# A change to a kernel

A Trainium2 kernel in raw Bass. Each change is traced through the code before it is run; then its result is given, and at the end why.

## The inputs

From the reference program:

~~~python
D_MODEL = 1024
BATCH = 1
SEQ = 512
DEPTH = 2
DEC_BATCH = 1
DEC_SEQ = 64
PAST_LEN = 256
CHUNK = 64
WINDOW = 128
WIN_CHUNKS = WINDOW // CHUNK
HEAD_DIM = 64
N_Q_HEADS = 8
N_KV_HEADS = 2
Q_PER_KV = N_Q_HEADS // N_KV_HEADS
ATT_WIDTH = N_Q_HEADS * HEAD_DIM
KV_WIDTH = N_KV_HEADS * HEAD_DIM
ROPE_THETA = 10000.0
GM_GROUPS = 4
GM_CH = 128
GM_WIDTH = GM_GROUPS * GM_CH
GM_CHUNK = 128
D_MIX = ATT_WIDTH + GM_WIDTH
D_IN = ATT_WIDTH + 2 * KV_WIDTH + 2 * GM_WIDTH
N_EXPERTS = 16
N_EXPERT_GROUPS = 4
EXPERTS_PER_GROUP = N_EXPERTS // N_EXPERT_GROUPS
TOP_K = 2
D_EXPERT = 512
ALPHA = (2 * DEPTH) ** 0.25
BETA = (8 * DEPTH) ** -0.25
LN_EPS = 1e-5
NEG_INF = -1e30
kernel_name = "hymba_swa_sink_gmlp_grouped_moe_stream_step"
_drawn_inputs = setup_inputs
def setup_inputs(seed: int = 0) -> dict:
    key = jax.random.key(seed)
    ks = jax.random.split(key, 24)
    f32 = jnp.float32
    n = lambda k, s: jax.random.normal(k, s, f32)
    cache_len = min(WINDOW, PAST_LEN)
    col_scale = jnp.concatenate([
        jnp.ones((ATT_WIDTH + KV_WIDTH,), f32), jnp.full((KV_WIDTH,), BETA, f32),
        jnp.full((GM_WIDTH,), BETA, f32), jnp.ones((GM_WIDTH,), f32)])
    return {
        "x_prompt": n(ks[0], (BATCH, SEQ, D_MODEL)),
        "x_sample": n(ks[1], (DEC_BATCH, DEC_SEQ, D_MODEL)),
        "cache_k": n(ks[2], (DEPTH, DEC_BATCH, cache_len, N_KV_HEADS, HEAD_DIM)),
        "cache_v": n(ks[3], (DEPTH, DEC_BATCH, cache_len, N_KV_HEADS, HEAD_DIM)),
        "w_in": n(ks[4], (DEPTH, D_MODEL, D_IN)) * (D_MODEL ** -0.5) * col_scale,
        "sinks": 0.5 * n(ks[5], (DEPTH, N_Q_HEADS)),
        "gm_ln_g": 1.0 + 0.02 * n(ks[6], (DEPTH, GM_GROUPS, GM_CH)),
        "gm_ln_b": 0.02 * n(ks[7], (DEPTH, GM_GROUPS, GM_CH)),
        "gm_ws": n(ks[8], (DEPTH, GM_GROUPS, GM_CHUNK, GM_CHUNK)) * (0.5 * GM_CHUNK ** -0.5),
        "gm_bs": 1.0 + 0.1 * n(ks[9], (DEPTH, GM_GROUPS, GM_CHUNK)),
        "out_norm_a": 1.0 + 0.02 * n(ks[10], (DEPTH, ATT_WIDTH)),
        "out_norm_b": 1.0 + 0.02 * n(ks[11], (DEPTH, GM_WIDTH)),
        "w_o": n(ks[12], (DEPTH, D_MIX, D_MODEL)) * (D_MIX ** -0.5) * BETA,
        "ln1_g": 1.0 + 0.02 * n(ks[13], (DEPTH, D_MODEL)),
        "ln1_b": 0.02 * n(ks[14], (DEPTH, D_MODEL)),
        "w_router": n(ks[15], (D_MODEL, N_EXPERTS)) * (D_MODEL ** -0.5),
        "router_bias": 0.01 * n(ks[16], (N_EXPERTS,)),
        "w_gate": n(ks[17], (DEPTH, N_EXPERTS, D_MODEL, D_EXPERT)) * (D_MODEL ** -0.5),
        "w_up": n(ks[18], (DEPTH, N_EXPERTS, D_MODEL, D_EXPERT)) * (D_MODEL ** -0.5) * BETA,
        "w_down": n(ks[19], (DEPTH, N_EXPERTS, D_EXPERT, D_MODEL)) * (D_EXPERT ** -0.5) * BETA,
        "ln2_g": 1.0 + 0.02 * n(ks[20], (DEPTH, D_MODEL)),
        "ln2_b": 0.02 * n(ks[21], (DEPTH, D_MODEL)),
    }
def setup_inputs(seed=0):
    import zlib
    import numpy as np
    out = dict(_drawn_inputs(seed))
    spreads = {}
    factors = {'sinks': 8.0, 'gm_ln_g': 7.362, 'gm_ln_b': 7.668, 'out_norm_a': 5.17, 'out_norm_b': 11.878}
    for name, (base, spread) in spreads.items():
        noise = np.random.default_rng([zlib.crc32(name.encode()), seed]).standard_normal(out[name].shape)
        drawn = base * np.exp(spread * noise) if base else spread * noise
        out[name] = __import__('jax').numpy.asarray(drawn.astype(out[name].dtype))
    for name, factor in factors.items():
        out[name] = (out[name] * factor).astype(out[name].dtype)
    return out
~~~

## The kernel

This version passes the check below. Parts that the changes do not touch are left out, as marked.

~~~python
from contextlib import ExitStack
import numpy as np
import concourse.bass as bass
from concourse import mybir
F32 = mybir.dt.float32
F32R = mybir.dt.float32r
I32 = mybir.dt.int32
BF16 = mybir.dt.bfloat16
U32 = mybir.dt.uint32
ALU = mybir.AluOpType
ACT = mybir.ActivationFunctionType
AX = mybir.AxisListType.X
P = 128
D = 1024
KT_N = D // P
SEQ, DEC, PAST = 512, 64, 256
DEPTH = 2
NT = 5
ROWS = NT * P
HALF = 512
NE = 16
# ... lines 22 to 38 left out
RB = 4
RX = 6
SO_MOE = UNITS_PROJ + UNITS_WO
# ... lines 42 to 47 stand in the diff
    def fill(name, bank):
        at[name] = (bank, count[bank], 0)
        count[bank] += 1
    for t in range(NT):
        for h in range(2):
            fill(("xt", t, h), "EF"[h])
# ... lines 54 to 81 left out
    for t in range(3, NT + 3):
# ... lines 83 to 101 left out
        if t < NT + 2:
            for h in range(2):
                fill(("mt", t - 2, h), "EF"[h])
        for h in range(2):
            fill(("rt", t - 3, h), "CD"[h])
    fill(("logit", NT - 1), "H")
    fill("rank", "H")
    for e in (0, 1, 2):
        fill(("index", e), "G")
    for name, bank in ((("xe", 0), "E"), (("xe", 1), "F"), ("gate", "A"), ("up", "B"), ("down0", "C"),
# ... lines 112 to 117 stand in the diff
          ln2_g, ln2_b, c_rope, c_mask, c_ident, c_router, c_ints, c_nowhere,
          y_prompt, y_sample, k_prompt, v_prompt, k_sample, v_sample, gmv_sample):
    FILL, NFILL = fill_plan()
    ctx = ExitStack()
    with ctx:
        def sb(name, shape, dt=F32):
            return ctx.enter_context(nc.sbuf_tensor(name, shape, dt))
        def sem(name):
            return ctx.enter_context(nc.semaphore(name))
        def over(base, name, shape, dt=F32, at=0):
            return nc.alloc_sbuf_tensor_at(name, shape, dt, offset=base + at)
# ... lines 129 to 132 left out
        base_t = nc.sbuf_base
        arena_t = sb("arena_t", [P, 2 * KT_N * ROWS])
        base_m = nc.sbuf_base
        arena_m = sb("arena_m", [P, NT * (3 * HALF + 256)])
        table = sb("table", [P, 4, HALF])
        rope = sb("rope", [P, NT, 2, 64])
        ident = sb("ident", [P, P])[:, :]
        small = sb("small", [P, 416])
# ... lines 141 to 146 stand in the diff
        mixed_upper = over(base_t, "mixed_upper", [P, 2, HALF], at=36864)
        keys_hi = over(base_t, "keys_hi", [P, 7 * P], F32R)
        keys_lo = over(base_t, "keys_lo", [P, 7 * P], F32R, at=3584)
# ... lines 150 to 157 left out
        h_hi = over(base_t, "h_hi", [P, 4, 2 * P], F32R)
        h_lo = over(base_t, "h_lo", [P, 4, 2 * P], F32R, at=4096)
        raw_far = over(base_t, "raw_far", [P, RX - RB, 4, HALF], at=8192)
        xe_hi = over(base_t, "xe_hi", [P, KT_N, 2 * P], F32R, at=24576)
        xe_lo = over(base_t, "xe_lo", [P, KT_N, 2 * P], F32R, at=32768)
# ... lines 163 to 166 left out
        QB = 4 * NT * HALF
# ... lines 168 to 183 left out
        y_first = over(base_t, "y_first", [P, NT - 1, D], at=8192)
        y_first_last = over(base_m, "y_first_last", [P, D])
        y_second = over(base_m, "y_second", [P, NT, D], at=8 * HALF)
        before, ones, iota = consts[:, 0:P], consts[:, P:2 * P], consts[:, 2 * P:3 * P]
# ... lines 188 to 191 left out
        at = [0]
        def sm(*shape):
            n = int(np.prod(shape))
            at[0] += n
            v = small[:, at[0] - n:at[0]]
            if len(shape) == 2:
                return v.rearrange("p (a b) -> p a b", a=shape[0])
            return v
        sink, bs, rbias, eps = sm(8), sm(4), sm(NE), sm(1)
        top, ntop, den, rden = sm(2, 8), sm(2, 8), sm(2, 8), sm(2, 8)
        sink_top, esink = sm(2, 8), sm(2, 8)
# ... lines 203 to 209 stand in the diff
        stats = shared[:, 0:24].rearrange("p (t h b) -> p t h b", t=2, h=2)
        logits = shared[:, 24:24 + NT * NE]
        spare = ws.rearrange("p g n -> p (g n)")
# ... lines 213 to 216 left out
        offset, spread_cols = spare[:, 408:408 + NE], spare[:, 424:424 + 4 * NE]
        def rcols(k, n, name):
            return over(base_m, name, [P, n], at=3 * QB + 320 * k)
        score, sel, in_group, sel2, pick1, pick2, rcol = (
            rcols(k, NT * NE, n) for k, n in enumerate(("score", "sel", "in_group", "sel2", "pick1", "pick2", "rcol")))
        group8, best1, group_left, best8, best2, left16 = (
            over(base_m, f"last_{k}", [P, 16], at=3 * QB + 4224 + 64 * k)[:, 0:n] for k, n in enumerate((8, 8, 8, 8, 8, 16)))
        work = over(base_m, "work_wide", [P, 6 * NT * NG], at=3 * QB + 4608)
        r20 = [over(base_m, f"r20_{k}", [P, NT * NG], at=3 * QB + 2880 + 96 * k) for k in range(4)]
        r5 = [over(base_m, f"r5_{k}", [P, NT], at=3 * QB + 3840 + 32 * k) for k in range(7)]
        local = over(base_m, "local", [P, 2 * NT], at=2 * QB + 8 * D)
# ... lines 228 to 233 stand in the diff
        parts = sb("parts", [P, 2 * NT, 4], BF16)
        cur_src = sb("cur_src", [P, ON_CHIP], I32)
        ov_pair, ov_src = sb("ov_pair", [P, 2], I32), sb("ov_src", [P, 1], I32)
# ... lines 237 to 242 stand in the diff
        raw_in = [sem(f"raw_in{i}") for i in range(RX)]
        hi_done = sem("hi_done")
        lo_done = sem("lo_done")
        half_used = sem("half_used")
        x0_in, x1_in, x_in, boot = sem("x0_in"), sem("x1_in"), sem("x_in"), sem("boot")
        go = sem("go")
        held_pool, held_act, held_dve, held_pe, held_sp = (sem("held_" + n) for n in ("pool", "act", "dve", "pe", "sp"))
        x_ready = sem("x_ready")
        layer_in = sem("layer_in")
        ws_in, mask_in, consts_in = sem("ws_in"), sem("mask_in"), sem("consts_in")
        hi_x, hi_m, hi_e, hi_h = sem("hi_x"), sem("hi_m"), sem("hi_e"), sem("hi_h")
        upper_out, joined = sem("upper_out"), sem("joined")
        q_done, k_done = sem("q_done"), sem("k_done")
        vn_done = sem("vn_done")
        hi_k, hi_q, tril_done = sem("hi_k"), sem("hi_q"), sem("tril_done")
        top_done, exp_done = sem("top_done"), sem("exp_done")
        norm_done = sem("norm_done")
        kv_out = sem("kv_out")
        ln1_g_in, ln1_b_in, table2_in = sem("ln1_g_in"), sem("ln1_b_in"), sem("table2_in")
        gm_var_done, gm_sd_done, rms_done, var1_done, sd1_done = (
            sem(n) for n in ("gm_var_done", "gm_sd_done", "rms_done", "var1_done", "sd1_done"))
        mean_done, square_done, sd2_done = (sem(n) for n in ("mean_done", "square_done", "sd2_done"))
        scaled = sem("scaled")
        x1_ready, x1_out = sem("x1_ready"), sem("x1_out")
        ln1_t_in, gained_done, logit_done = sem("ln1_t_in"), sem("gained_done"), sem("logit_done")
        tables_done = sem("tables_done")
        score_done, pick_done, slot_done = sem("score_done"), sem("pick_done"), sem("slot_done")
        slots_init, slots_out, idx_in = sem("slots_init"), sem("slots_out"), sem("idx_in")
        in_slot_done, rows_zero = sem("in_slot_done"), sem("rows_zero")
        cur_done = sem("cur_done")
        rows_in = [sem("rows_in0"), sem("rows_in1")]
        out_sent = [sem("out_sent0"), sem("out_sent1")]
        out_free = [sem("out_free0"), sem("out_free1")]
# ... lines 276 to 281 stand in the diff
        HALVES = UNITS // 2
        def nth(name, l, i=0, c=0):
            b, base, stride = FILL[name]
            return l * NFILL[b] + (i * stride if stride else 0) + (base + c + 1)
        def wait_filled(eng, name, l, i=0, c=0):
            eng.wait_ge(filled[FILL[name][0]], nth(name, l, i, c))
        def wait_free(eng, name, l, i=0, c=0):
            eng.wait_ge(freed[FILL[name][0]], nth(name, l, i, c))
        def wait_read(eng, name, l, i=0, c=0):
            eng.wait_ge(freed[FILL[name][0]], nth(name, l, i, c) + 1)
        def bank_of(name):
            return bank[FILL[name][0]]
        def done(ins, name):
            ins.then_inc(filled[FILL[name][0]], 1)
        def read(ins, name):
            ins.then_inc(freed[FILL[name][0]], 1)
# ... lines 298 to 314 left out
        def wait_place(sp, l, s, i=0):
            back = RB if RB <= s < SO_MOE + RB else RX
            sp.wait_ge(lo_done, unit_no(l, s, i) + 1 + RX - back)
# ... lines 318 to 337 left out
        def split_lo(dve, l, s, i=0):
            dve.wait_ge(hi_done, unit_no(l, s, i) + 1)
            n = width(s)
            dve.tensor_tensor(w_lo[:, s % RB, :, 0:n], raw_unit(s)[:, :, 0:n],
                              w_hi[:, s % RB, :, 0:n].bitcast(F32), ALU.subtract).then_inc(lo_done, 1)
        def wait_unit(pe, l, s, i=0):
            pe.wait_ge(lo_done, unit_no(l, s, i) + 1 + RX)
        def hi_out(act, name, l, dst, s, i=0, c=0):
            wait_filled(act, name, l, i, c)
            act.activation(dst, bank_of(name)[:, :].rearrange("p (k n) -> p k n", k=4), ACT.Copy).then_inc(s, 1)
        def lo_out(dve, name, l, lo, hi, s, value, i=0):
            dve.wait_ge(s, value)
            read(dve.tensor_tensor(lo, bank_of(name)[:, :].rearrange("p (k n) -> p k n", k=4), hi.bitcast(F32),
                                   ALU.subtract), name)
        def t_cols(buf, h, c):
            return buf[:, 4 * h:4 * h + 4, c * P:(c + 1) * P]
        PE_STEPS, ACT_STEPS, DVE_STEPS = 7, 11, 12
        def overflow(eng, l, past, body, apart, close=None, begin=None, otherwise=None):
            eng.wait_ge(slot_done, l + 1)
            eng.sem_inc(apart, 1)
            most = eng.value_load(count_max[0:1, 0:1], min_val=0, max_val=ROWS)
            with eng.If(most > P):
                if begin is not None:
                    begin()
                ran0 = eng.snap(past, min_val=0, max_val=DEPTH * OVB)
                with eng.Fori(0, NE) as e:
                    with eng.Fori(1, BLOCKS) as b:
                        body(e, b, ran0 + e * (BLOCKS - 1) + b - 1)
                if close is not None:
                    close(ran0 + OVB)
                eng.reg_add(past, past, OVB)
            if otherwise is not None:
                with eng.Else():
                    otherwise()
        def new_past(eng):
            past = eng.alloc_register("past")
# ... lines 374 to 376 left out
        def _(sp):
# ... lines 378 to 395 left out
            def down(l, s, e, i=0):
# ... lines 397 to 406 left out
            past = new_past(sp)
            with sp.Fori(0, DEPTH) as l:
# ... lines 409 to 416 left out
                sp.wait_ge(filled["F"], nth(("pt", NT - 1, 3), l))
                sp.sem_inc(held_sp, 1)
# ... lines 419 to 425 left out
                def block_units(e, b, ran):
                    srcs = [w[l, e, k * HALF:(k + 1) * HALF, :] for w in (w_gate, w_up) for k in range(2)]
                    srcs += [w_down[l, e, :, c * HALF:(c + 1) * HALF] for c in range(2)]
                    for n, src in enumerate(srcs):
                        sp.wait_ge(ov_dve, ran * DVE_STEPS + (1, 4, 5, 6, 7, 10)[n])
                        sp.dma_start(raw[:, n % RB, :, :], src.rearrange("(t p) n -> p t n", p=P)).then_inc(ov_unit, 16)
                def units_used(ran):
                    sp.wait_ge(ov_unit, ran * (16 * 6))
                    sp.sem_inc(held_sp, 1)
                    sp.wait_ge(ov_dve, ran * DVE_STEPS)
                    sp.sem_inc(held_sp, 1)
                    sp.wait_ge(ov_sent, ran * 16)
                    sp.sem_inc(held_sp, 1)
                overflow(sp, l, past, block_units, held_sp, units_used)
                with sp.If(l < DEPTH - 1):
# ... lines 441 to 459 stand in the diff
                    sp.dma_start(y_prompt[0, t * P:(t + 1) * P, :], x[:, t, :]).then_inc(stores, 16)
                else:
                    sp.dma_start(y_sample[0], x[0:DEC, 4, :]).then_inc(stores, 16)
            sp.wait_ge(stores, 16 * NT)
        @block.gpsimd
        def _(pool):
            def hold(s, v):
                pool.wait_ge(s, v)
                pool.sem_inc(held_pool, 1)
            pool.memset(eps, EPS).then_inc(go, 1)
# ... lines 470 to 475 stand in the diff
            pool.sem_inc(x_ready, 1)
            for dst, src in ((rope[:, :, :, :], c_rope.rearrange("(t p) c n -> p t c n", p=P)), (ints[:, :, :], c_ints),
                             (wrt[:, :, :], w_router.rearrange("(k p) e -> p k e", p=P)),
                             (rbias, router_bias.partition_broadcast(P))):
                pool.dma_start(dst, src).then_inc(boot, 16)
            hold(x_in, 16 * 2)
            pool.sem_inc(x_ready, NT - 2)
            for s in range(2):
                pool.sem_inc(out_free[s], 1)
            past = new_past(pool)
            with pool.Fori(0, DEPTH) as l:
# ... lines 487 to 502 left out
                hold(ws_in, 48 * l + 48)
                pool.affine_select(out=ws[:, :, :], in_=ws[:, :, :], compare_op=ALU.is_ge, fill=0.0, base=0,
                                   pattern=[[0, 4], [-1, P]], channel_multiplier=1).then_inc(tril_done, 1)
                hold(k_done, NT * l + NT)
                for dst, src in ((k_prompt[l, 0], kv[:, 3, 0:P]), (v_prompt[l, 0], kv[:, 3, P:256]),
                                 (k_sample[l, 0], kv[0:DEC, 4, 0:P]), (v_sample[l, 0], kv[0:DEC, 4, P:256])):
# ... lines 509 to 514 stand in the diff
                for t in range(NT):
                    hold(x1_ready, NT * l + t + 1)
                    pool.dma_start(x1_dram[t * P:(t + 1) * P, :], x[:, t, :]).then_inc(x1_out, 16)
                    if t == 0:
                        hold(filled["D"], nth(("s", NT - 1, 3), l))
                        pool.dma_start(consts[:, :], c_router).then_inc(consts_in, 16)
                        hold(consts_in, 16 * l + 16)
# ... lines 522 to 525 left out
                        pool.tensor_scalar(iota_far[:, :], iota, -float(OOB), None, ALU.add).then_inc(tables_done, 1)
                pool.dma_start(table[:, 0:2, :], ln2_g[l].rearrange("(a c) -> a c", a=2).partition_broadcast(P)).then_inc(table2_in, 16)
                pool.dma_start(table[:, 2:4, :], ln2_b[l].rearrange("(a c) -> a c", a=2).partition_broadcast(P)).then_inc(table2_in, 16)
# ... lines 529 to 534 left out
                def scatter(e):
                    pool.indirect_dma_start(
                        out=y2_dram, out_offset=bass.IndirectOffsetOnAxis(ap=idx[:, e, 0:1].bitcast(U32), axis=0),
                        in_=expert_out[:, e % 2, :], in_offset=None,
                        bounds_check=2 * ROWS - 1, oob_is_err=False).then_inc(out_sent[e % 2], 16)
# ... lines 540 to 547 left out
                hold(slots_init, 16 * l + 16)
                hold(slot_done, l + 1)
                for c in range(2 * NT):
                    pool.indirect_dma_start(
                        out=slot_dram, out_offset=bass.IndirectOffsetOnAxis(ap=slots[:, c:c + 1].bitcast(U32), axis=0),
                        in_=ints[:, c, :], in_offset=None, bounds_check=NSLOT - 1, oob_is_err=False) \
                        .then_inc(slots_out, 16)
# ... lines 555 to 561 stand in the diff
                def send(e):
# ... lines 563 to 574 stand in the diff
                    pool.indirect_dma_start(
                        out=rows[:, 0, :], out_offset=None, in_=x1_dram,
                        in_offset=bass.IndirectOffsetOnAxis(ap=ov_src[:, 0:1].bitcast(U32), axis=0),
                        bounds_check=ROWS - 1, oob_is_err=False).then_inc(ov_rows, 16)
                    hold(ov_act, ran * ACT_STEPS + 11)
                    hold(ov_dve, ran * DVE_STEPS + 12)
                    pool.indirect_dma_start(
                        out=y2_dram, out_offset=bass.IndirectOffsetOnAxis(ap=ov_pair[:, 0:1].bitcast(U32), axis=0),
# ... lines 583 to 586 left out
            pool.wait_ge(kv_out, 16 * 5 * DEPTH)
        @block.scalar
        def _(act):
            act.wait_ge(go, 1)
            past = new_past(act)
            def pair_hi(name, l, dst, s):
                wait_filled(act, name, l)
                act.activation(dst, bank_of(name)[:, :].rearrange("p (k n) -> p k n", k=4)[:, :, 0:DEC], ACT.Copy).then_inc(s, 1)
            def upper_rows(name, l, dst, n=HALF):
                wait_filled(act, name, l)
                act.activation(dst[0:DEC, 0:n], bank_of(name)[DEC:P, 0:n], ACT.Copy).then_inc(upper_out, 1)
# ... lines 598 to 604 left out
            for t in range(NT):
                rows_hi_x(0, t)
                if t == 0:
                    split_hi(act, 0, 0)
                    act.wait_ge(raw_in[1], 16)
                    act.sem_inc(held_act, 1)
                    act.dma_start(x[:, 1, :], x_prompt[0, P:2 * P, :]).then_inc(x1_in, 16)
                    act.dma_start(x[:, 2:4, :], x_prompt[0, 2 * P:SEQ, :].rearrange("(t p) d -> p t d", p=P)).then_inc(x_in, 16)
# ... lines 613 to 616 left out
            with act.Fori(0, DEPTH) as l:
# ... lines 618 to 769 left out
                def expert_rows_out(i, c):
                    act.wait_ge(out_free[c % 2], l * (NE // 2) + i + (c // 2 + 1))
                    act.sem_inc(held_act, 1)
                    for h in range(2):
                        wait_filled(act, f"down{h}", l, i, c)
                        read(act.activation(expert_out[:, c % 2, h * HALF:(h + 1) * HALF], bank_of(f"down{h}")[:, :], ACT.Copy),
                             f"down{h}")
# ... lines 777 to 803 left out
                def block_act(e, b, ran):
                    def hi(dst, src, after):
                        act.wait_ge(ov_pe, ran * PE_STEPS + after)
                        act.activation(dst, src, ACT.Copy).then_inc(ov_act, 1)
                    def unit_hi(n):
                        act.wait_ge(ov_unit, 16 * (ran * 6 + n + 1))
                        act.activation(w_hi[:, n % RB, :, :], raw[:, n % RB, :, :], ACT.Copy).then_inc(ov_act, 1)
# ... lines 811 to 814 left out
                    act.wait_ge(ov_pe, ran * PE_STEPS + 3)
                    act.activation(act_gate[:, 0, :], bank["A"][:, :], ACT.Silu).then_inc(ov_act, 1)
                    hi(h_hi[:, :, 0:P], bank["G"][:, :].rearrange("p (k n) -> p k n", k=4), 5)
                    for n in (4, 5):
                        unit_hi(n)
# ... lines 820 to 825 stand in the diff
                    else:
                        wait_half(act, l, UNITS - RB + s)
# ... lines 828 to 850 stand in the diff
                        act.wait_ge(mean_done, NT * l + t + 1)
                        act.activation(y_second[:, t, :], x[:, t, :], ACT.Square, bias=mv[:, t, 0:1],
                                       accum_out=mv[:, t, 1:2]).then_inc(square_done, 1)
                        act.drain()
                        act.activation(sd[:, t:t + 1], mv[:, t, 1:2], ACT.Sqrt, scale=1.0 / D, bias=eps).then_inc(sd2_done, 1)
# ... lines 856 to 866 left out
        def _(dve):
            dve.sem_inc(lo_done, RX)
            past = new_past(dve)
            def heads(ap, n):
                return ap.rearrange("p (h c d) -> p h c d", h=n, c=2)
            def rotate(psum, n, t, dst, name):
# ... lines 873 to 879 left out
                last = dve.tensor_tensor(dst4[:, :, 1, :], src[:, :, 0, :], sin[:, 1, :].unsqueeze(1).to_broadcast([P, n, 32]), ALU.mult)
# ... lines 881 to 896 left out
            def join(l, g):
                n = width(2 * g)
                part = bank_of(("proj", g, NT - 1))[0:DEC, 0:n]
# ... lines 900 to 920 left out
            with dve.Fori(0, DEPTH) as l:
# ... lines 922 to 931 left out
                for c in range(4 * NT):
                    ins = dve.bn_aggr(gm_var[:, c, :], gm_stats[:, c, :])
# ... lines 934 to 1349 left out
                def block_dve(e, b, ran):
                    def lo(dst, src, hi, after):
                        dve.wait_ge(ov_act, ran * ACT_STEPS + after)
                        dve.tensor_tensor(dst, src, hi.bitcast(F32), ALU.subtract).then_inc(ov_dve, 1)
                    def unit_lo(n, after):
                        lo(w_lo[:, n % RB, :, :], raw[:, n % RB, :, :], w_hi[:, n % RB, :, :], after)
                    dve.wait_ge(ov_idx, 16 * (ran + 1))
                    dve.tensor_copy(ov_src[:, :], ov_pair[:, 1:2]).then_inc(ov_dve, 1)
# ... lines 1358 to 1361 left out
                    dve.wait_ge(ov_act, ran * ACT_STEPS + 7)
                    dve.wait_ge(ov_pe, ran * PE_STEPS + 4)
                    dve.tensor_tensor(hidden[:, 0, :], act_gate[:, 0, :], bank["B"][:, :], ALU.mult).then_inc(ov_dve, 1)
                    lo(h_lo[:, :, 0:P], bank["G"][:, :].rearrange("p (k n) -> p k n", k=4), h_hi[:, :, 0:P], 8)
                    for n in (4, 5):
# ... lines 1367 to 1373 stand in the diff
                                                    op0=ALU.mult, op1=ALU.add, **sums)
                def add_first(t):
                    dve.wait_ge(scaled, NT * l + t + 1)
                    dve.sem_inc(held_dve, 1)
                    dve.wait_ge(y_first_in[t], 16 * l + 16)
                    dve.sem_inc(held_dve, 1)
                    add_output(t, 0, y_first[:, t, :] if t < 4 else y_first_last[:, :])
# ... lines 1381 to 1413 stand in the diff
                        if more and t:
                            rows_lo_x(l + 1, t - 1)
# ... lines 1416 to 1422 stand in the diff
                    tail(False)
        @block.tensor
        def _(pe):
# ... lines 1426 to 1428 left out
            pe.sem_inc(held_pe, 1)
            def turn(name, l, srcs, i=0, c=0):
                wait_free(pe, name, l, i, c)
                for k, src in enumerate(srcs):
                    ins = pe.transpose(bank_of(name)[:, k * P:(k + 1) * P], src, ident)
                done(ins, name)
            def product(name, a_hi, a_lo, units, n, last=None, then=None):
# ... lines 1436 to 1438 left out
                for m, (slot, k, j) in enumerate(steps):
                    for b, (a, w) in enumerate(passes):
                        ins = pe.matmul(out, a[:, k, 0:P], w[:, slot, j, 0:n], start=(m == b == 0),
                                        stop=(m == len(steps) - 1 and b == len(passes) - 1))
                    if last is not None and m == 3:
                        ins.then_inc(half_used, 1)
# ... lines 1445 to 1447 left out
            def projection(l, g, t):
# ... lines 1449 to 1455 left out
                product(("proj", g, t), hi, lo, [(2 * g % RB, 0), ((2 * g + 1) % RB, 4)], width(2 * g),
                        last=True if t == NT - 1 else None, then=second)
            def turn_rows(l, t):
                pe.wait_ge(x_ready, NT * l + (t + 1))
                for h in range(2):
                    turn(("xt", t, h), l, [x[:, t, (4 * h + k) * P:(4 * h + k + 1) * P] for k in range(4)])
# ... lines 1462 to 1476 stand in the diff
            head(0)
            pe.wait_ge(boot, 16 * 4)
            pe.sem_inc(held_pe, 1)
            with pe.Fori(0, DEPTH) as l:
# ... lines 1481 to 1492 left out
                def values(t, j):
# ... lines 1494 to 1496 left out
                    for a in range(2):
# ... lines 1498 to 1505 left out
                        for b in range(0 if t else 1, 2):
                            ins = pe.matmul(bank_of(("o", t))[:, h * 64:(h + 1) * 64], probs_t[:, j % 2, 2 * a + b, :], v[b],
# ... lines 1508 to 1512 left out
                def scores(t):
                    wait_read(pe, ("qt", t), l)
                    k0 = t * P if t < NT - 1 else 5 * P
                    for j in range(4):
# ... lines 1517 to 1519 left out
                        for a in range(2):
                            for n, (qs, ks) in enumerate(((q_hi, keys_hi), (q_hi, keys_lo), (q_lo, keys_hi))):
                                ins = pe.matmul(bank_of(name)[:, a * 256:(a + 1) * 256],
# ... lines 1523 to 1525 left out
                def gmlp(n):
                    name = ("gm", n)
                    wait_free(pe, name, l)
                    if n < 4:
                        ins = pe.matmul(bank_of(name)[:, :], ws_t[:, n, :], gv[:, 0:4, n * P:(n + 1) * P], start=True, stop=True)
                    else:
                        for g in range(4):
                            ins = pe.matmul(bank_of(name)[:, g * P:(g + 1) * P], ws_t[:, g, :], gv[:, 4, g * P:(g + 1) * P],
# ... lines 1534 to 1539 left out
                def output(t, first=None, second=None):
# ... lines 1541 to 1549 left out
                    for c in range(2):
# ... lines 1551 to 1560 left out
                        product(("wo", c, t), hi, lo, [(2 * c % RB, 0), ((2 * c + 1) % RB, 4)], HALF,
                                last=True if t == NT - 1 else None, then=(halves, last_unit if t == 0 else second)[c])
# ... lines 1563 to 1658 left out
                def indices(experts):
# ... lines 1660 to 1662 left out
                    for n, e in enumerate(experts):
                        pe.wait_ge(in_slot_done, ON_CHIP * l + (e + 1))
                        for c in range(NT):
                            ins = pe.matmul(bank_of(name)[:, 4 * n:4 * n + 4], in_slot[:, e, c, :], parts[:, 2 * c, :],
# ... lines 1667 to 1675 left out
                def wide(name, s, i, c):
                    wait_free(pe, name, l, i, c)
                    out = bank_of(name)[:, :]
                    for k in range(2):
# ... lines 1680 to 1682 left out
                        for t in range(4):
                            for a, w in ((xe_hi, w_hi), (xe_hi, w_lo), (xe_lo, w_hi)):
                                ins = pe.matmul(out, a[:, 4 * k + t, (c % 2) * P:(c % 2 + 1) * P], w[:, (s + k) % RB, t, :],
# ... lines 1686 to 1693 left out
                def down(s, i, c):
                    wait_read(pe, "ht", l, i, c)
                    cols = slice((c % 2) * P, (c % 2 + 1) * P)
                    for j in range(2):
                        wait_unit(pe, l, s + j, i)
                        for h in range(2):
                            if j == 0:
                                wait_free(pe, f"down{h}", l, i, c)
                            for r in range(2):
                                for a, w in ((h_hi, w_hi), (h_hi, w_lo), (h_lo, w_hi)):
                                    ins = pe.matmul(bank_of(f"down{h}")[:, :], a[:, 2 * j + r, cols], w[:, (s + j) % RB, 2 * r + h, :],
# ... lines 1705 to 1729 left out
                def block_pe(e, b, ran):
                    def turned(out, srcs):
                        for k, src in enumerate(srcs):
                            ins = pe.transpose(out[:, k * P:(k + 1) * P], src, ident)
                        ins.then_inc(ov_pe, 1)
                    def three_pass(out, a_hi, a_lo, units, after):
                        pe.wait_ge(ov_dve, ran * DVE_STEPS + after)
                        steps = [(slot, k0 + j, j) for slot, k0 in units for j in range(4)]
                        for m, (slot, k, j) in enumerate(steps):
                            for n, (a, w) in enumerate(((a_hi, w_hi), (a_hi, w_lo), (a_lo, w_hi))):
                                ins = pe.matmul(out[:, :], a[:, k, 0:P], w[:, slot, j, :],
                                                start=m == n == 0, stop=m == len(steps) - 1 and n == 2)
                        ins.then_inc(ov_pe, 1)
                    pe.wait_ge(ov_rows, 16 * (ran + 1))
                    for h in range(2):
                        turned(bank["EF"[h]], [rows[:, 0, (4 * h + k) * P:(4 * h + k + 1) * P] for k in range(4)])
                    three_pass(bank["A"], xe_hi, xe_lo, [(0, 0), (1, 4)], 5)
                    three_pass(bank["B"], xe_hi, xe_lo, [(2, 0), (3, 4)], 7)
                    pe.wait_ge(ov_dve, ran * DVE_STEPS + 8)
# ... lines 1749 to 1766 stand in the diff
_OUTS = [(1, SEQ, D), (1, DEC, D), (DEPTH, 1, P, 2, 64), (DEPTH, 1, P, 2, 64), (DEPTH, 1, DEC, 2, 64),
         (DEPTH, 1, DEC, 2, 64), (DEPTH, 1, DEC, HALF)]
def constants():
    f = np.float32
    inv = np.power(f(10000.0), -np.arange(32, dtype=f) / f(32)).astype(f)
    pos = np.concatenate([np.arange(SEQ), PAST + np.arange(DEC), np.zeros(ROWS - SEQ - DEC)]).astype(f)
# ... lines 1773 to 1806 left out
def kernel(**inputs):
# ... lines 1808 to 1815 left out
    for name, a in arrays.items():
        args.append(nc.dram_tensor(name, a.shape, mybir.dt.from_np(a.dtype), kind="ExternalInput").ap())
    for i, shape in enumerate(_OUTS):
        args.append(nc.dram_tensor(f"out_{i}", shape, F32, kind="ExternalOutput").ap())
# ... lines 1820 to 1822 left out
~~~

## The check

Each version is built for the chip and then run in the instruction-level simulator with its race detector on. The run must end, and the outputs must be finite and agree with the reference within bounds. A version can fail by a data race, a semaphore race, a deadlock, NaN or inf, wrong values, a read of memory that it has not written, or a refusal by the build. The simulator fills memory that was never written with NaN and refuses most reads of bytes that still belong to an earlier tile.

## Change 1, to the kernel above

~~~diff
--- before.py
+++ after.py
@@ -42,6 +42,7 @@
 SO_BODY = SO_MOE + 4
 SO_LAST = SO_BODY + BODIES * BODY_UNITS
 OVB = NE * (BLOCKS - 1)
+SECOND_ON_PE = 3
 def fill_plan():
     count = dict.fromkeys("ABCDEFGH", 0)
     at = {}
@@ -112,6 +113,9 @@
                        ("down1", "D"), ("ht", "G")):
         at[name] = (bank, count[bank], 2)
         count[bank] += NE
+    for t in range(NT):
+        for h in range(2):
+            fill(("last", t, h), ("GH", "CD")[t % 2][h])
     return at, count
 def build(nc, x_prompt, x_sample, cache_k, cache_v, w_in, sinks, gm_ln_g, gm_ln_b, gm_ws, gm_bs,
           out_norm_a, out_norm_b, w_o, ln1_g, ln1_b, w_router, router_bias, w_gate, w_up, w_down,
@@ -141,6 +145,7 @@
         ints = sb("ints", [P, 2 * NT, 2], I32)
         wrt = sb("wrt", [P, KT_N, NE])
         ws = sb("ws", [P, 4, P])
+        cache_at = nc.sbuf_base
         cache = sb("cache", [P, 2, P])
         x_turned = over(base_t, "x_turned", [P, NT - 1, 2, KT_N, P], F32R)
         x_pair = over(base_t, "x_pair", [P, KT_N, P], F32R, at=32768)
@@ -203,7 +208,7 @@
         gm_var, gm_sd, gm_rs = sm(4 * NT, 2), sm(4 * NT), sm(4 * NT)
         mv, sd, rs = sm(NT, 2), sm(NT), sm(NT)
         sq, rms, rn = sm(NT, 2), sm(NT, 2), sm(NT, 2)
-        w12, warm = sm(NT, 2), sm(6)
+        w12, warm, last_row = sm(NT, 2), sm(6), sm(1)
         shared = sm(4 * NT * 6)
         gm_stats = shared.rearrange("p (a b) -> p a b", b=6)
         ln1_t, padding = sm(2, KT_N), sm(NT)
@@ -228,6 +233,9 @@
         first_idx = over(base_m, "first_idx", [P, ON_CHIP], at=2 * QB + 8 * D + 160)
         ranked = over(base_m, "ranked", [P, NT, ON_CHIP], at=2 * QB + 8 * D + 192)
         in_slot = over(base_m, "in_slot", [P, ON_CHIP, NT, P], BF16, at=QB + 4 * HALF)
+        place_of = [over(base_m, f"place_of{t}", [P, P], F32R, at=2 * QB + 8 * D + 512 * t) for t in range(NT - 1)]
+        place_of.append(nc.alloc_sbuf_tensor_at("place_of4", [P, P], F32R, offset=cache_at + 512))
+        iota_late = nc.alloc_sbuf_tensor_at("iota_late", [P, P], F32, offset=cache_at)
         slots = sb("slots", [P, 2 * NT], I32)
         count_max = sb("count_max", [P, 1], I32)
         idx = sb("idx", [P, NE, 2], I32)
@@ -237,6 +245,7 @@
         x1_dram = nc.dram_tensor("x1_rows", [ROWS, D], F32, kind="Internal").ap()
         y2_dram = nc.dram_tensor("y2_rows", [2 * ROWS, D], F32, kind="Internal").ap()
         slot_dram = nc.dram_tensor("slot_rows", [NSLOT, 2], I32, kind="Internal").ap()
+        zero_dram = nc.dram_tensor("zero_row", [1, D], F32, kind="Internal").ap()
         bank = {b: ctx.enter_context(nc.psum_tensor("bank" + b, [P, HALF], F32)) for b in "ABCDEFGH"}
         filled = {b: sem("filled" + b) for b in "ABCDEFGH"}
         freed = {b: sem("freed" + b) for b in "ABCDEFGH"}
@@ -276,6 +285,9 @@
         y_first_in = [sem(f"y_first_in{t}") for t in range(NT)]
         y_second_in = [sem(f"y_second_in{t}") for t in range(NT)]
         stores = sem("stores")
+        hi_y = sem("hi_y")
+        zero_out, second_zero, iota_in, row_done, places_done = (
+            sem(n) for n in ("zero_out", "second_zero", "iota_in", "row_done", "places_done"))
         ov_pe, ov_act, ov_dve = sem("ov_pe"), sem("ov_act"), sem("ov_dve")
         ov_unit, ov_idx, ov_rows, ov_sent = sem("ov_unit"), sem("ov_idx"), sem("ov_rows"), sem("ov_sent")
         block = ctx.enter_context(nc.Block())
@@ -441,19 +453,23 @@
                     for s in range(RB):
                         load_proj(l + 1, s, DEPTH - 1)
                 sp.sem_inc(held_sp, 1)
-                def load_outputs(j):
-                    for t in range(NT):
-                        n = P if t < 4 else DEC
-                        first = y_first[0:n, t, :] if t < 4 else y_first_last[0:n, :]
-                        sp.dma_start((first, y_second[0:n, t, :])[j],
-                                     y2_dram[2 * P * t:2 * P * t + 2 * n, :].rearrange("(p j) n -> p j n", j=2)[:, j, :]) \
-                            .then_inc((y_first_in, y_second_in)[j][t], 16)
+                def load_output(t, j):
+                    n = P if t < 4 else DEC
+                    first = y_first[0:n, t, :] if t < 4 else y_first_last[0:n, :]
+                    sp.dma_start((first, y_second[0:n, t, :])[j],
+                                 y2_dram[2 * P * t:2 * P * t + 2 * n, :].rearrange("(p j) n -> p j n", j=2)[:, j, :]) \
+                        .then_inc((y_first_in, y_second_in)[j][t], 16)
                 sp.wait_ge(lo_done, RX + UNITS * (l + 1))
                 sp.sem_inc(held_sp, 1)
-                for j in range(2):
-                    sp.wait_ge(out_free[j], (NE // 2) * (l + 1) + 1)
-                    sp.sem_inc(held_sp, 1)
-                    load_outputs(j)
+                wait_filled(sp, "ht", l, 0, NE - 1)
+                sp.sem_inc(held_sp, 1)
+                sp.wait_ge(out_free[1], (NE // 2) * (l + 1))
+                sp.sem_inc(held_sp, 1)
+                sp.wait_ge(out_free[0], (NE // 2) * (l + 1) + 1)
+                sp.sem_inc(held_sp, 1)
+                for t in range(NT):
+                    for j in range(2):
+                        load_output(t, j)
             for t in range(NT):
                 sp.wait_ge(x_ready, NT * DEPTH + t + 1)
                 if t < 4:
@@ -470,6 +486,7 @@
             hold(go, 1)
             pool.memset(x[DEC:P, 4, :], 0.0).then_inc(go, 1)
             hold(go, 2)
+            pool.dma_start(zero_dram, x[DEC:DEC + 1, 4, :]).then_inc(zero_out, 16)
             hold(x0_in, 16 * 2)
             pool.sem_inc(x_ready, 1)
             hold(x1_in, 16)
@@ -509,6 +526,10 @@
                     pool.dma_start(dst.rearrange("s h d -> s (h d)"), src).then_inc(kv_out, 16)
                 hold(vn_done, NT * l + NT)
                 pool.dma_start(gmv_sample[l, 0], gv[0:DEC, 4, :]).then_inc(kv_out, 16)
+                hold(zero_out, 16)
+                for a in range(0, SEQ + DEC, DEC):
+                    pool.dma_start(y2_dram[2 * a:2 * a + 2 * DEC, :].rearrange("(p j) n -> p j n", j=2)[:, 1, :],
+                                   zero_dram[0].partition_broadcast(DEC)).then_inc(second_zero, 16)
                 pool.dma_start(table[:, 0:2, :], ln1_g[l].rearrange("(a c) -> a c", a=2).partition_broadcast(P)).then_inc(ln1_g_in, 16)
                 hold(filled["F"], nth(("mt", 0, 1), l))
                 pool.dma_start(ln1_shift, ln1_b[l].rearrange("(a c) -> a c", a=2).partition_broadcast(P)).then_inc(ln1_b_in, 16)
@@ -555,7 +576,16 @@
                 hold(slots_out, 16 * 2 * NT * (l + 1))
                 pool.dma_start(idx[:, :, :], slot_dram.rearrange("(e s) o -> s e o", e=NE)[0:P, :, :],
                                allow_slow_non_contiguous=True).then_inc(idx_in, 16)
+                pool.dma_start(iota_late[:, :], c_router[:, 2 * P:3 * P]).then_inc(iota_in, 16)
                 hold(idx_in, 16 * l + 16)
+                hold(second_zero, 16 * 9 * (l + 1))
+                def places():
+                    hold(iota_in, 16 * l + 16)
+                    pool.tensor_copy(last_row, idx[:, NE - 1, 1:2]).then_inc(row_done, 1)
+                    hold(row_done, l + 1)
+                    for t in range(NT):
+                        ins = pool.tensor_scalar(place_of[t][:, :], iota_late[:, :], float(P * t), last_row, ALU.add, ALU.is_equal)
+                    ins.then_inc(places_done, 1)
                 def gather_next(e):
                     hold(filled["F"], nth(("xe", 1), l, 0, e - 2))
                     gather(e, idx[:, e, 1:2])
@@ -563,12 +593,17 @@
                     for c in range(2):
                         hold(freed["CD"[c]], nth(f"down{c}", l, 0, e) + 1)
                     scatter(e)
-                    hold(out_sent[e % 2], 16 * (l * (NE // 2) + e // 2 + 1))
+                    hold(out_sent[e % 2], 16 * (l * (NE // 2 - e % 2) + e // 2 + 1))
                     pool.sem_inc(out_free[e % 2], 1)
                 for e in range(NE):
                     if e + 4 < NE:
                         gather_next(e + 4)
-                    send(e)
+                    if e < NE - 1:
+                        send(e)
+                    else:
+                        pool.sem_inc(out_free[1], 1)
+                    if e == NE - 5:
+                        places()
                 def block_rows(e, b, ran):
                     pool.dma_start(ov_pair[:, :], slot_dram[bass.ds(e * CAP + b * P, P), :]).then_inc(ov_idx, 16)
                     hold(ov_dve, ran * DVE_STEPS + 1)
@@ -820,6 +855,9 @@
                     act.wait_ge(ov_pe, ran * PE_STEPS + 6)
                     act.activation(expert_out[:, 0, 0:HALF], bank["C"][:, :], ACT.Copy).then_inc(ov_act, 1)
                     act.wait_ge(ov_sent, 16 * (ran + 1))
+                def last_hi():
+                    for h in range(2):
+                        hi_out(act, f"down{h}", l, t_cols(xe_hi, h, 1), hi_y, 0, NE - 1)
                 def next_split(s):
                     if s % 2:
                         wait_filled(act, "down1", l, 0, NE - 2 + s // 2)
@@ -828,23 +866,22 @@
                     split_hi(act, l + 1, s)
                 def after_blocks(ran):
                     with act.If(l < DEPTH - 1):
-                        for s in range(RB):
+                        for s in range(2):
                             next_split(s)
                     act.sem_inc(held_act, 1)
                 def no_blocks():
                     with act.If(l < DEPTH - 1):
                         for s in range(2):
                             next_split(s)
-                    expert_rows_out(0, NE - 1)
-                    with act.If(l < DEPTH - 1):
-                        for s in range(2, RB):
-                            next_split(s)
-                    act.sem_inc(held_act, 1)
-                overflow(act, l, past, block_act, held_act, after_blocks, lambda: expert_rows_out(0, NE - 1), no_blocks)
+                    last_hi()
+                overflow(act, l, past, block_act, held_act, after_blocks, last_hi, no_blocks)
                 act.wait_ge(x1_out, 16 * NT * (l + 1))
                 act.sem_inc(held_act, 1)
                 for t in range(NT):
                     act.activation(x[:, t, :], x[:, t, :], ACT.Copy, scale=ALPHA).then_inc(scaled, 1)
+                with act.If(l < DEPTH - 1):
+                    for s in range(2, RB):
+                        next_split(s)
                 act.activation(warm[:, 0:1], eps, ACT.Sqrt)
                 def tail(more):
                     def spread(t):
@@ -1367,7 +1404,20 @@
                         unit_lo(n, 5 + n)
                     dve.wait_ge(ov_pe, ran * PE_STEPS + 7)
                     dve.tensor_copy(expert_out[:, 0, HALF:D], bank["D"][:, :]).then_inc(ov_dve, 1)
-                overflow(dve, l, past, block_dve, held_dve)
+                def last_lo():
+                    for h in range(2):
+                        lo_out(dve, f"down{h}", l, t_cols(xe_lo, h, 1), t_cols(xe_hi, h, 1), hi_y, 2 * l + (h + 1))
+                def next_splits(units):
+                    with dve.If(l < DEPTH - 1):
+                        for s in units:
+                            split_lo(dve, l + 1, s)
+                def after_blocks(ran):
+                    next_splits(range(2))
+                    dve.sem_inc(held_dve, 1)
+                def no_blocks():
+                    next_splits(range(2))
+                    last_lo()
+                overflow(dve, l, past, block_dve, held_dve, after_blocks, last_lo, no_blocks)
                 def add_output(t, j, y, **sums):
                     n = P if t < 4 else DEC
                     return dve.scalar_tensor_tensor(out=x[0:n, t, :], in0=y[0:n, :], scalar=w12[0:n, t, j:j + 1], in1=x[0:n, t, :],
@@ -1381,33 +1431,44 @@
                 def add_second(t):
                     dve.wait_ge(y_second_in[t], 16 * l + 16)
                     dve.sem_inc(held_dve, 1)
+                    add_output(t, 1, y_second[:, t, :])
+                def add_last(t):
                     n = P if t < 4 else DEC
-                    add_output(t, 1, y_second[:, t, :], accum_out=mv[0:n, t, 0:1])
-                    dve.drain()
-                    dve.tensor_scalar(mv[:, t, 0:1], mv[:, t, 0:1], -1.0 / D, None, ALU.mult).then_inc(mean_done, 1)
+                    dve.drain()
+                    for h in range(2):
+                        name = ("last", t, h)
+                        wait_filled(dve, name, l)
+                        part = x[0:n, t, h * HALF:(h + 1) * HALF]
+                        read(dve.scalar_tensor_tensor(out=part, in0=bank_of(name)[0:n, :], scalar=w12[0:n, t, 1:2], in1=part,
+                                                      op0=ALU.mult, op1=ALU.add, accum_out=sq[0:n, t, h:h + 1]), name)
+                    dve.drain()
+                    dve.tensor_scalar(mv[:, t, 0:1], sq[:, t, 0:1], sq[:, t, 1:2], -1.0 / D, ALU.add, ALU.mult).then_inc(mean_done, 1)
                 def normalise(t):
                     dve.wait_ge(sd2_done, NT * l + t + 1)
                     spread(t, table[:, 2:4, :]).then_inc(x_ready, 1)
-                with dve.If(l < DEPTH - 1):
-                    for s in range(RB - 1):
-                        split_lo(dve, l + 1, s)
                 def tail(more):
                     dve.wait_ge(table2_in, 32 * l + 32)
                     dve.sem_inc(held_dve, 1)
-                    dve.drain()
-                    for t in range(NT):
+                    dve.memset(sq[DEC:P, NT - 1, :], 0.0)
+                    dve.drain()
+                    def add_before(t):
                         add_first(t)
-                    dve.memset(mv[DEC:P, NT - 1, 0:1], 0.0)
-                    dve.drain()
+                        if more and t >= SECOND_ON_PE:
+                            dve.drain()
+                            add_second(t)
                     def centre_2(t):
                         dve.drain()
                         xt = x[:, t, :].rearrange("p (a c) -> p a c", a=2)
                         dve.scalar_tensor_tensor(out=xt, in0=xt, scalar=mv[:, t, 0:1], in1=table[:, 0:2, :],
                                                  op0=ALU.add, op1=ALU.mult)
-                    add_second(0)
+                    add_before(0)
+                    add_before(1)
+                    add_last(0)
                     for t in range(NT):
+                        if t + 2 < NT:
+                            add_before(t + 2)
                         if t + 1 < NT:
-                            add_second(t + 1)
+                            add_last(t + 1)
                         dve.wait_ge(square_done, NT * l + t + 1)
                         dve.sem_inc(held_dve, 1)
                         centre_2(t)
@@ -1416,7 +1477,8 @@
                         normalise(t)
                     if more:
                         rows_lo_x(l + 1, NT - 1)
-                        split_lo(dve, l + 1, RB - 1)
+                        for s in range(2, RB):
+                            split_lo(dve, l + 1, s)
                 with dve.If(l < DEPTH - 1):
                     tail(True)
                 with dve.If(l > DEPTH - 2):
@@ -1462,15 +1524,17 @@
             def warm_products(n):
                 for _ in range(n):
                     pe.matmul(bank_of(("proj", 0, 0))[:, :], w_hi[:, 0, 0, 0:P], w_hi[:, 0, 0, :], start=True, stop=True)
-            def head(l, between=False):
+            def head(l, between=None):
                 turn_rows(l, 0)
                 for t in range(NT):
                     if 2 <= t + 1 < NT:
                         turn_rows(l, t + 1)
-                    if t == 0 and between:
+                    if t == 0 and between is not None:
                         warm_products(5)
                     wait_read(pe, ("xt", t, 1), l)
                     projection(l, 0, t)
+                    if between is not None and t + SECOND_ON_PE < NT:
+                        between(t + SECOND_ON_PE, True)
                     if t == 0:
                         turn_rows(l, 1)
             past = new_past(pe)
@@ -1749,18 +1813,56 @@
                     turned(bank["G"], [hidden[:, 0, k * P:(k + 1) * P] for k in range(4)])
                     for c in range(2):
                         three_pass(bank["CD"[c]], h_hi, h_lo, [(c, 0)], 10 + c)
-                overflow(pe, l, past, block_pe, held_pe)
+                def blocks_read(ran):
+                    pe.wait_ge(ov_act, ran * ACT_STEPS)
+                    pe.sem_inc(held_pe, 1)
+                    pe.wait_ge(ov_dve, ran * DVE_STEPS)
+                    pe.sem_inc(held_pe, 1)
+                overflow(pe, l, past, block_pe, held_pe, blocks_read)
+                def last_rows(t, stop=False):
+                    n = P if t < 4 else DEC
+                    for h in range(2):
+                        name = ("last", t, h)
+                        wait_free(pe, name, l)
+                        pe.sem_inc(held_pe, 1)
+                        wait_read(pe, f"down{h}", l, 0, NE - 1)
+                        for k, y in enumerate((xe_hi, xe_lo)):
+                            ins = pe.matmul(bank_of(name)[0:n, :], place_of[t][:, 0:n], t_cols(y, h, 1),
+                                            start=(k == 0), stop=(stop and k == 1))
+                        if stop:
+                            done(ins, name)
+                def second_rows(t):
+                    n = P if t < 4 else DEC
+                    pe.wait_ge(y_second_in[t], 16 * l + 16)
+                    pe.sem_inc(held_pe, 1)
+                    for h in range(2):
+                        name = ("last", t, h)
+                        done(pe.matmul(bank_of(name)[0:n, :], ident[0:n, 0:n], y_second[0:n, t, h * HALF:(h + 1) * HALF],
+                                       start=False, stop=True), name)
+                wait_free(pe, ("last", 0, 0), l)
+                for _ in range(10):
+                    pe.matmul(bank_of(("last", 0, 0))[:, :], h_hi[:, 0, 0:P], h_hi[:, 0:2, :], start=True, stop=True)
+                pe.wait_ge(places_done, l + 1)
+                pe.sem_inc(held_pe, 1)
+                last_rows(0)
+                last_rows(1)
+                second_rows(0)
+                second_rows(1)
                 with pe.If(l < DEPTH - 1):
+                    for t in range(2, SECOND_ON_PE):
+                        last_rows(t)
+                        second_rows(t)
                     wait_unit(pe, l + 1, 0)
                     wait_free(pe, ("proj", 0, 0), l + 1)
                     pe.sem_inc(held_pe, 1)
-                    pe.wait_ge(y_second_in[0], 16 * l + 16)
-                    pe.sem_inc(held_pe, 1)
-                    warm_products(10)
                     pe.wait_ge(mean_done, NT * l + 2)
                     pe.sem_inc(held_pe, 1)
-                    warm_products(4)
-                    head(l + 1, True)
+                    warm_products(6)
+                    head(l + 1, last_rows)
+                with pe.If(l > DEPTH - 2):
+                    for t in range(2, NT):
+                        last_rows(t)
+                        second_rows(t)
 _INS = ["x_prompt", "x_sample", "cache_k", "cache_v", "w_in", "sinks", "gm_ln_g", "gm_ln_b", "gm_ws", "gm_bs",
         "out_norm_a", "out_norm_b", "w_o", "ln1_g", "ln1_b", "w_router", "router_bias", "w_gate", "w_up", "w_down",
         "ln2_g", "ln2_b"]
~~~

### Trace

1. Hunks in order.
- `SECOND_ON_PE = 3`; `fill_plan` gains ten ("last", t, h) fills on G,H (even t) or C,D (odd t).
- New SBUF views: `place_of0..3` in arena_m, `place_of4` and `iota_late` over `cache`, and `last_row` in `small`.
- New DRAM `zero_dram`; semaphores `hi_y`, `zero_out`, `second_zero`, `iota_in`, `row_done`, `places_done`.
- SP: output loads move behind ht(15), out_free[1] and out_free[0].
- Pool: writes zeros to y2's odd rows, builds `place_of`, no longer scatters expert 15.
- ACT/DVE: `last_hi`/`last_lo` split expert 15's output into xe columns 128:256; unit splits move.
- DVE tail: `add_before`/`add_last` with PSUM input.
- PE: `last_rows`, `second_rows`, interleaving in `head`.

2. Does `small` [P,416] still hold everything? The sm calls sum as 29 + 64 + 32 = 125; gm 80 gives 205; mv/sd/rs 20 gives 225; sq/rms/rn 30 gives 255; w12 10 + warm 6 + last_row 1 gives 272; shared 120 gives 392; ln1_t 16 + padding 5 gives 413. It fits.

3. Where do the `place_of` bytes lie? QB = 10240, so 2*QB + 8*D = 28672. Four tiles of 512 end at 30720 = 3*QB, where `score` begins. `local`, `first_idx`, `ranked` share the first tile, but they serve slot making, and `places()` runs after `send(11)`. `y_second` occupies 4096..24576, so it stays clear. `first_idx` has 32 bytes before `ranked`, bounding ON_CHIP at 8, so `in_slot` ends by 12288+10240 = 22528. Next-layer writes at 28672 fall in row t=4 of a [P,NT,HALF] buffer at 2*QB, which follows projection t=4, later in PE order than `last_rows(3)` and `last_rows(4)`.

4. Is expert 15 always slot j=1? The old code loaded j=0 once out_free[0] counted expert 14, without waiting for 15. So 15 only ever appears as the second choice, and `w12[..., 1:2]` is the matching weight. Tokens of 15 read zeros in `y_second`, then receive the permutation product. Overflow rows of 15 still go through y2, outside the 128 rows of `idx[:, 15, 1:2]`. No double count.

5. Zero rows: range(0, 576, 64) is nine DMAs, and `hold(second_zero, 16 * 9 * (l + 1))` matches. Scatters come later on Pool, behind that hold. Previous-layer y2 loads precede `vn_done` through the x chain.

6. Source of `zero_dram`: x[64,4,:], memset and ordered by `hold(go, 2)`. Could another engine rewrite that row before the read ends? The Pool waits `hold(zero_out, 16)` before issuing the ln1 gain load, so any write needing that table is ordered. The earlier residual add on tile 4 is left out, so this stays unproven.

7. out_free[1]: initial 1, sends 1,3,..,13 give 8, and the bare inc at e=15 gives 9. SP waits 8 for l=0, reached after `send(13)`, whose out_sent hold precedes it; out_free[0] waits 9, after `send(14)`. For l=1 expert 1 needs 8+0+1 = 9, met. out_sent[1] gets 7 per layer; target 16*(7l + e//2 + 1) fits.

8. Early output loads: y_first sits on raw_far 8192..24576, freed by `lo_done >= RX + UNITS*(l+1)`. The hidden and gate buffers are finished when ht(15) is filled. Overflow loads precede via `units_used`. Closed.

9. `last_hi` writes xe columns 128:256 after down(15) fills; PE read those columns for gate/up earlier in its order. Overflow blocks use 0:P only. `hi_y` rises by 2 a layer and `lo_out` waits 2l+1, 2l+2. Bank C/D reads by ACT precede `freed`, since DVE waits hi_y first.

10. Pool's `tensor_scalar` computes (iota+128t == row) into F32R with SBUF operands only; `row_done` orders `last_row`. `idx` src for empty slots is out of range, giving zero rows. `iota_late` is guarded by iota_in.

11. PSUM groups: `last_rows(t)` opens with start=True on G,H or C,D, and `second_rows` adds with start=False. last(0) and last(1) are in different banks; last(2) waits for the read of last(0). The Trainium skill says a `first_mm` clears its whole bank and quadrants; no other open group shares these. For t=4, 64 partitions are written and read, and `sq[DEC:P, 4]` is memset.

12. Done/read balance per (t,h): with a next layer, t=0,1,2 complete in `second_rows`, t=3,4 via `stop=True` in `head`; DVE adds second for t>=3 only. In the last layer all five go through `second_rows` and DVE adds none. One fill, one read each.

13. Can `head` deadlock with the tail? PE waits mean 2: DVE needs last(0), last(1), filled before. DVE trip 1 adds last(2) (filled), does rows_lo_x(0), normalise(1). PE projects (0,0), fills last(3); DVE trip 2 takes it, does rows_lo_x(1), normalise(2). PE turns row 2, projects (0,1), fills last(4); DVE trip 3 takes it. Then rows 3 and 4 follow. Projection banks are in left-out lines; with E,F on xt, the interleave ends at t=1, which leaves C,D,G,H to later tiles only if tiles 0 and 1 avoid them.

14. Units: head needs only units 0,1, split in after_blocks/no_blocks; 2,3 are split by ACT after scaling and DVE at tail end. SP raw loads precede. No cycle. ACT's square scratch into y_second follows mean_done, after PE (or DVE, for t=3,4 with a next layer) read it.

15. x hazards in DVE: `dve.drain()` precedes each add_last and centre; the memset of sq is drained too. One PSUM input per instruction, legal.

16. Who reloads `cache` for l+1 while PE still reads `place_of4` in head? The load and its wait are in left-out lines. PE reads it at head's t=1. The printed lines do not show a clobber, so this remains the main open risk.

17. Weighing: counts, spans and orders on printed lines close. The riskiest new access is `place_of4` over `cache`, read late by PE; `places_done` orders its write, the next cache load being unseen. The zero-row source is second. The forecast is a pass, with a data race as the likeliest failure.

Verdict before the run: it passes the check (chance of passing: 62 in 100).

### Result

The version passed the check.

## Why change 1 passed

A near version deadlocked:

~~~text
DeadlockException: Deadlock detected!
simulate(): machine quiescent with 9 timeline(s) still parked — deadlock:
  Core 0: DVE waits for PE, PE waits for DVE.
  The program has branches, so an instruction said to be still to come may never run.
  Core 0: DVE is stuck at I-3592 (TensorScalarPtr, kernel.py:1442): filledC (Sem102) is 35 and must be >= 36. PE I-4060 (Matmult, kernel.py:1503) adds 1 on each pass of its loop, and PE is stuck in that loop at I-6441; 24 more instructions would add to it.
[cut]
~~~

From that version to this one:

~~~diff
--- before.py
+++ after.py
@@ -1532,8 +1532,8 @@
                     if t == 0 and between is not None:
                         warm_products(5)
-                    if between is not None and SECOND_ON_PE <= t + 2 < NT:
-                        between(t + 2, True)
                     wait_read(pe, ("xt", t, 1), l)
                     projection(l, 0, t)
+                    if between is not None and t + SECOND_ON_PE < NT:
+                        between(t + SECOND_ON_PE, True)
                     if t == 0:
                         turn_rows(l, 1)
~~~

The riskiest place is the loop of waits between PE's `head` and DVE's tail. DVE trip t runs `add_last(t + 1)` before `normalise(t)`, whose `x_ready` increment lets PE run `turn_rows` for row t. So last(t + 1) must be filled before PE waits for row t.

Here `between(t + SECOND_ON_PE, True)` stands after `projection(l, 0, t)`. At t=0 it fills last(3) before `turn_rows(l, 1)` and, on the next trip, `turn_rows` for row 2. At t=1 it fills last(4), before row 3 is turned at t=2. Last(0) to last(2) are filled before `head`.

The near version called `between(t + 2, True)` under `SECOND_ON_PE <= t + 2 < NT`, so last(3) came only at t=1, after `turn_rows` for row 2. That turn needs `normalise(2)`, which stands behind `add_last(3)`, which needs last(3): a cycle. The message fits: a DVE TensorScalarPtr lacks one fill of `filledC` (35, needs 36), and ("last", 3, 0) is on bank C. That PE sat at row 2's `x_ready` wait is likely; the message does not name that wait. The deciding rule, that an engine runs its waits in program order, is seen in the code and the message.

The trace in hindsight. The forecast was right, and step 13 decided it: last(3) filled after projection (0,0), last(4) after (0,1), each with no PE wait in front of it on the DVE trip that takes it. It also set row 2's turn after trip 2, which takes last(3), and row 3's after trip 3, which takes last(4); the near version breaks the first of these orders by asking for row 2 before it fills last(3). The recounts hold: `small` 413 of 416, `place_of` 28672 to 30720, nine zero DMAs, out_free[1] at 8 after `send(13)` and 9 after the bare increment. Steps 3 (the next-layer buffer at 2*QB), 6, 10 (empty slots), 13 (projection banks) and 16 rest partly on left-out lines. The pass settles the doubts of 6, 13 and 16 for the simulator and its race detector; a chip run is not run.

To carry over. When matmuls are interleaved into the next layer's head, list for each row which fill the other engine takes before it releases that row, and check that the fill is issued before the wait for the row.
